# A change to a kernel

A Trainium2 kernel in Tile. Each change is traced through the code before it is run; then its result is given, and at the end why.

## The inputs

From the reference program:

~~~python
D_MODEL = 1024
BATCH = 1
SEQ = 2048
DEPTH = 1
CONV_WIDTH = D_MODEL // 2
CONV_K = 3
RWKV_WIDTH = D_MODEL - CONV_WIDTH
HEAD_SIZE = 64
RWKV_HEADS = RWKV_WIDTH // HEAD_SIZE
D_DECAY_LORA = 64
D_AAA_LORA = 64
D_GATE_LORA = 128
D_FF = -(-8 * D_MODEL // (3 * 256)) * 256
N_MOD = 6
DEEPNORM_ALPHA = (2.0 * DEPTH) ** 0.25
DEEPNORM_BETA = (8.0 * DEPTH) ** -0.25
LN_EPS = 1e-5
GN_EPS = 64e-5
N_CONV_COLS = 3 * CONV_WIDTH
N_SHIFT_COLS = 3 * RWKV_WIDTH + D_DECAY_LORA + D_AAA_LORA + D_GATE_LORA
N_IN_COLS = N_CONV_COLS + N_SHIFT_COLS
kernel_name = "hymba_conv_rwkv7_deepnorm_adaln"
_drawn_inputs = setup_inputs
def setup_inputs(seed: int = 0) -> dict:
    key = jax.random.key(seed)
    ks = jax.random.split(key, 24)
    def nrm(k, shape, scale):
        return jax.random.normal(k, shape, jnp.float32) * scale
    L, D = DEPTH, D_MODEL
    return {
        "x": nrm(ks[0], (BATCH, SEQ, D), 1.0),
        "c": nrm(ks[1], (BATCH, D), 1.0),
        "w_mod": nrm(ks[2], (L, D, N_MOD * D), 0.1 * D ** -0.5),
        "b_mod": nrm(ks[3], (L, N_MOD * D), 0.02),
        "w_in": nrm(ks[4], (L, D, N_IN_COLS), D ** -0.5),
        "conv_w": nrm(ks[5], (L, CONV_K, CONV_WIDTH), CONV_K ** -0.5),
        "mu_shift": jax.random.uniform(ks[6], (L, N_SHIFT_COLS), jnp.float32),
        "w0": jax.random.uniform(ks[7], (L, RWKV_WIDTH), jnp.float32, -5.0, -1.0),
        "w_decay_up": nrm(ks[8], (L, D_DECAY_LORA, RWKV_WIDTH), 0.1 * D_DECAY_LORA ** -0.5),
        "a0": nrm(ks[9], (L, RWKV_WIDTH), 0.1),
        "a_up": nrm(ks[10], (L, D_AAA_LORA, RWKV_WIDTH), 0.1 * D_AAA_LORA ** -0.5),
        "g_up": nrm(ks[11], (L, D_GATE_LORA, RWKV_WIDTH), D_GATE_LORA ** -0.5),
        "k_k": 0.85 + nrm(ks[12], (L, RWKV_WIDTH), 0.02),
        "k_a": 1.0 + nrm(ks[13], (L, RWKV_WIDTH), 0.02),
        "r_k": nrm(ks[14], (L, RWKV_HEADS, HEAD_SIZE), 0.1),
        "lnx_g": 1.0 + nrm(ks[15], (L, RWKV_WIDTH), 0.02),
        "lnx_b": nrm(ks[16], (L, RWKV_WIDTH), 0.02),
        "w_out": nrm(ks[17], (L, D, D), DEEPNORM_BETA * D ** -0.5),
        "ln1_g": 1.0 + nrm(ks[18], (L, D), 0.02),
        "ln1_b": nrm(ks[19], (L, D), 0.02),
        "w_ffn_in": nrm(ks[20], (L, D, 2 * D_FF), D ** -0.5),
        "w_ffn_out": nrm(ks[21], (L, D_FF, D), DEEPNORM_BETA * D_FF ** -0.5),
        "ln2_g": 1.0 + nrm(ks[22], (L, D), 0.02),
        "ln2_b": nrm(ks[23], (L, D), 0.02),
    }
def setup_inputs(seed=0):
    import zlib
    import numpy as np
    out = dict(_drawn_inputs(seed))
    spreads = {}
    factors = {'w_decay_up': 8.0,
     'a0': 7.069,
     'a_up': 7.212,
     'k_k': 32.986,
     'k_a': 8.0,
     'lnx_g': 23.344,
     'lnx_b': 24.348,
     'ln1_g': 2.793,
     'ln1_b': 2.72,
     'ln2_g': 7.95,
     'ln2_b': 8.219}
    for name, (base, spread) in spreads.items():
        noise = np.random.default_rng([zlib.crc32(name.encode()), seed]).standard_normal(out[name].shape)
        drawn = base * np.exp(spread * noise) if base else spread * noise
        out[name] = __import__('jax').numpy.asarray(drawn.astype(out[name].dtype))
    for name, factor in factors.items():
        out[name] = (out[name] * factor).astype(out[name].dtype)
    return out
~~~

## The kernel

This version passes the check below. Parts that the changes do not touch are left out, as marked.

~~~python
import collections
import functools
import itertools
import math
from contextlib import ExitStack
import concourse.bass as bass
import concourse.tile as tile
from concourse import mybir
from concourse._compat import with_exitstack
F32 = mybir.dt.float32
F32R = mybir.dt.float32r
AF = mybir.ActivationFunctionType
ALU = mybir.AluOpType
AX = mybir.AxisListType
PSUM = bass.MemoryType.PSUM
DRAM = bass.MemoryType.DRAM
P = 128
D = 1024
KT = D // P
S = 2048
DFF = 2816
FT = DFF // P
FK = FT // 2
FFS = [k + h * FK for k in range(FK) for h in range(2)]
NQ = 4
QT = S // NQ
C = 64
NC_Q = QT // C
NHP = 4
HB = 16
HT = 1024
FB = 2
MMB, RBB = 3, 2
ORDER = (
# ... lines 35 to 39 left out
FIRST = 8
AHEAD = 3
MOD_AT = {(0, 3): (2,), (1, 0): (3,), (1, 1): (4,), (1, 2): (5,)}
D_SS, D_B, D_SC, D_PQ, D_U, D_S, D_X, D_PT, D_G = 3.5, 6.0, 4.0, 34.0, 1.7, 1.85, 1.2, 12.0, 2.5
MM = 0.216
ALPHA = 2.0 ** 0.25
LN_EPS = 1e-5
GN_EPS = 64e-5
KAPPA = 0.5 * math.exp(-0.5)
V_W0, V_A0, V_KK, V_KA, V_RK, V_LG, V_LB = 0, 4, 8, 12, 16, 20, 24
V_MU = 28
V_CW = 42
V_LN1G, V_LN1B = 54, 62
V_BMOD = 70
NV = 118
K_ID, K_BLK, K_MASK, K_RST = 0, 128, 256, 512
NK = 1024
class Interleave:
    def __init__(self):
        self.now, self.tasks = 0.0, []
    def spawn(self, task):
        self.tasks.append([self.now, None, task])
    def side(self):
        for t in self.tasks:
            if t[0] <= self.now and (t[1] is None or t[1]()):
                try:
                    cost, wait, *cond = next(t[2])
                except StopIteration:
                    self.tasks.remove(t)
                    return True
                self.now += cost
                t[0], t[1] = self.now + wait, cond[0] if cond else None
                return True
        return False
    def __call__(self, stream):
        more = True
        while more or self.tasks:
            if self.side():
                continue
            cost = next(stream, 0) if more else None
            if cost == 0:
                more = False
            elif cost is not None:
                self.now += cost
            elif self.tasks and not self.side():
                self.now = min(t[0] for t in self.tasks if t[0] > self.now)
@with_exitstack
def kernel_body(
    ctx: ExitStack,
    tc: tile.TileContext,
    xT: bass.AP,
# ... lines 91 to 100 left out
    wfo: bass.AP,
    rows: bass.AP,
    cst: bass.AP,
    ginit: bass.AP,
    out: bass.AP,
    dbg=None,
):
    nc = tc.nc
    act, dve, pool, pe = nc.scalar, nc.vector, nc.gpsimd, nc.tensor
    load = nc.sync.dma_start
    const = ctx.enter_context(tc.tile_pool(name="const", bufs=1))
    dram = ctx.enter_context(tc.tile_pool(name="dram", bufs=1, space=DRAM))
    psum = ctx.enter_context(tc.tile_pool(name="psum", bufs=1, space=PSUM))
    yT = dram.tile([KT, P, S], F32, name="yT")
    h2d = dram.tile([KT, P, S], F32, name="h2d")
    xhd = dram.tile([S, D], F32, name="xhd")
    gtd = dram.tile([D], F32, name="gtd")
    fd = dram.tile([S // HT, 7, FK, P, 512], F32, name="fd")
    vecs = const.tile([P, NV], F32, name="vecs")
    load(out=vecs, in_=vec)
    cs = const.tile([P, KT], F32, name="cs")
    load(out=cs, in_=cT)
    kst = const.tile([P, NK], F32, name="kst")
# ... lines 124 to 127 left out
    ones = const.tile([P, P], F32, name="ones")
    dve.memset(ones, 1.0)
    nhalf = const.tile([P, 16], F32, name="nhalf")
    dve.memset(nhalf, -0.5)
    pmod = const.tile([P, 40], F32, name="pmod")
    sh1, sc1p, gt1p, sh2, sc2 = (pmod[:, 8 * i:8 * i + 8] for i in range(5))
    s_c = const.tile([P, KT], F32, name="s_c")
    th_c = const.tile([P, KT], F32, name="th_c")
# ... lines 136 to 138 left out
    def mm_tile(name):
        return psum.tile([P, 512], F32, tag="mm", name=name, bufs=MMB)
    def mod_sum(j, acc):
        for kt in range(KT):
            for n in range(2):
                ns = slice(n * 512, (n + 1) * 512)
                w = lnp.tile([P, 512], F32, tag="xr", name=f"wm{j}_{kt}_{n}", bufs=2)
                load(out=w, in_=wmod2[j - 2, kt, :, ns])
                if kt == 0:
                    dve.tensor_scalar(acc[:, ns], w, s_c[:, 0:1], None, ALU.mult)
                else:
                    dve.scalar_tensor_tensor(out=acc[:, ns], in0=w, scalar=s_c[:, kt:kt + 1], in1=acc[:, ns],
                                             op0=ALU.mult, op1=ALU.add)
    def mod_cols(j, acc):
        ps = mm_tile(f"psm{j}")
        for n in range(KT):
            pe.matmul(ps[:, n:n + 1], acc[:, n * P:(n + 1) * P], ones[:, 0:1], start=True, stop=True)
        dve.tensor_tensor(out=pmod[:, j * 8:j * 8 + 8], in0=ps[:, :KT],
                          in1=vecs[:, V_BMOD + j * 8:V_BMOD + j * 8 + 8], op=ALU.add)
    def mod_row(acc, bpool):
        for n in range(2):
            ns = slice(n * 512, (n + 1) * 512)
            ps = mm_tile(f"psm5_{n}")
            pe.matmul(ps, ones, acc[:, ns], start=True, stop=True)
            br = bpool.tile([1, 512], F32, tag="cg", name=f"br{n}", bufs=1)
            load(out=br, in_=rows[4, ns].unsqueeze(0))
            dve.scalar_tensor_tensor(out=br, in0=ps[0:1, :], scalar=1.0, in1=br, op0=ALU.add, op1=ALU.add)
            load(out=gtd[ns].unsqueeze(0), in_=br)
    def split(hi, lo, raw, lo_eng=None):
        act.copy(out=hi, in_=raw)
        (lo_eng or pool).tensor_sub(lo, raw, hi)
    def mm3(ps, lh, ll, rh, rl, start, stop):
        pe.matmul(ps, lh, rh, start=start, stop=False)
        pe.matmul(ps, lh, rl, start=False, stop=False)
        pe.matmul(ps, ll, rh, start=False, stop=stop)
    wp = ctx.enter_context(tc.tile_pool(name="wp", bufs=1))
    hp_ = ctx.enter_context(tc.tile_pool(name="hp", bufs=1))
    lnp = ctx.enter_context(tc.tile_pool(name="lnp", bufs=1))
    s2 = const.tile([P, 8], F32, name="s2")
    b2 = const.tile([P, 8], F32, name="b2")
    def f512(tag, name, bufs, dt=F32):
        return wp.tile([P, 512], dt, tag=tag, name=name, bufs=bufs)
    def half_weight(src, name):
        raw = f512("raw", "r" + name, 3)
        load(out=raw, in_=src)
        wh = f512("wh", "h" + name, 4, F32R)
        wl = f512("wl", "l" + name, 4, F32R)
        split(wh, wl, raw)
        return wh, wl
    def dense(mov, *tiles):
        pss = [mm_tile("d" + name) for _, name in tiles]
        for h in range(2):
            ws = [half_weight(w[:, 4 * h:4 * h + 4, :].rearrange("p k c -> p (k c)"), f"{name}_{h}")
                  for w, name in tiles]
            for k in range(4):
                kk, ks = 4 * h + k, slice(k * P, (k + 1) * P)
                for ps, (wh, wl) in zip(pss, ws):
                    for i, (l, r) in enumerate(((wh, mov[kk][0]), (wh, mov[kk][1]), (wl, mov[kk][0]))):
                        pe.matmul(ps, l[:, ks], r, start=kk == 0 and i == 0, stop=kk == KT - 1 and i == 2)
                        yield MM
        return pss
    def hpair(name):
        return [hp_.tile([P, QT], F32R, tag="hT", name=name + x, bufs=HB) for x in "hl"]
    def temp(name):
        return hp_.tile([P, 512], F32, tag="hT", name=name, bufs=HB)
    def norm_stats(z, u):
        st = lnp.tile([P, 2, 6], F32, tag="st", name="st" + u, bufs=2)
        for n in range(2):
            dve.bn_stats(out=st[:, n, :], in_=z[:, n * 512:(n + 1) * 512])
        return norm_scale(st, u)
    def norm_scale(st, u):
        mv = lnp.tile([P, 2], F32, tag="mv", name="mv" + u, bufs=2)
        dve.bn_aggr(out=mv, in_=st)
        rs = lnp.tile([P, 2], F32, tag="rs", name="rs" + u, bufs=2)
        pool.tensor_scalar(rs[:, 0:1], mv[:, 1:2], LN_EPS, None, ALU.add)
        pool.tensor_tensor(out=rs[:, 0:1], in0=rs[:, 0:1], in1=nhalf[:, 0:1], op=ALU.pow)
        dve.scalar_tensor_tensor(out=rs[:, 1:2], in0=mv[:, 0:1], scalar=-1.0, in1=rs[:, 0:1],
                                 op0=ALU.mult, op1=ALU.mult)
        return rs
    def out_proj(q, spawn):
        qs = slice(q * QT, (q + 1) * QT)
        ys = []
        for k in range(KT):
            raw = lnp.tile([P, QT], F32, tag="xr", name=f"yr{q}_{k}", bufs=2)
            load(out=raw, in_=yT[k, :, qs])
            hi, lo = hpair(f"y{q}_{k}")
            split(hi, lo, raw, dve)
            ys.append((hi, lo))
        xz = lnp.tile([P, 4, D], F32, tag="xz", name=f"xz{q}", bufs=1)
        load(out=xz, in_=x[qs, :].rearrange("(a p) d -> p a d", p=P))
        def add(n, mt):
            yield 0, 1.2
            pst = psum.tile([P, 4, P], F32, tag="rb", bufs=RBB, name=f"mtt{q}_{n}")
            for a in range(4):
                pe.transpose(pst[:, a, :], mt[:, a * P:(a + 1) * P], ident)
            xs = xz[:, :, n * P:(n + 1) * P]
            dve.scalar_tensor_tensor(out=xs, in0=xs, scalar=ALPHA, in1=pst, op0=ALU.mult, op1=ALU.add)
            yield 0.45, 0
        def norm():
            yield 0, 3.0
            for a in range(4):
                z = xz[:, a, :]
                rs = norm_stats(z, f"a{q}_{a}")
                act.activation(z, z, AF.Identity, scale=rs[:, 0:1], bias=rs[:, 1:2])
                t0 = q * QT + a * P
                load(out=xhd[t0:t0 + P, :], in_=z)
                hb = lnp.tile([P, KT, P], F32, tag="hb", name=f"hb{q}_{a}", bufs=1)
                yield 0, 5.0 if a else 7.0
                for n in range(2):
                    ps = psum.tile([P, 4, P], F32, tag="rb", bufs=RBB, name=f"ht{q}_{a}_{n}")
                    for i in range(4):
                        k = 4 * n + i
                        pe.transpose(ps[:, i, :], z[:, k * P:(k + 1) * P], ident)
                    for i in range(4):
                        k = 4 * n + i
                        act.activation(hb[:, k, :], ps[:, i, :], AF.Identity, scale=s2[:, k:k + 1],
                                       bias=b2[:, k:k + 1])
                    yield 0.45, 1.0
                load(out=h2d[:, :, t0:t0 + P].rearrange("k p t -> p k t"), in_=hb)
        for ns in ((0, 1), (2,), (3,), (4,), (5,), (6, 7)):
            pss = yield from dense(ys, *((wout[n], f"o{q}_{n}") for n in ns))
            for n, ps in zip(ns, pss):
                mt = lnp.tile([P, QT], F32, tag="mt", name=f"mt{q}_{n}", bufs=1)
                act.activation(mt, ps, AF.Identity, scale=gt1p[:, n:n + 1])
                spawn(add(n, mt))
        spawn(norm())
    with ExitStack() as ph1:
        rw = ph1.enter_context(tc.tile_pool(name="rw", bufs=1))
        dsc = ph1.enter_context(tc.tile_pool(name="dsc", bufs=1, space=DRAM))
        def first_mods():
            macc = lnp.tile([P, 4, D], F32, tag="xz", name="macc0", bufs=1)
            slots = (("ST", 2, rw), ("ST", 2, rw), ("Ns", 1, rw), ("BK", 1, rw), ("VS", 2, rw), ("VS", 2, rw),
                     ("hb", 1, lnp))
            def loads():
                for i in range(2 * KT):
                    if i < 3:
                        w = macc[:, 1 + i, :]
                    else:
                        tag, bufs, pool_ = slots[(i - 3) % len(slots)]
                        w = pool_.tile([P, KT * P], F32, tag=tag, name=f"wm0_{i}", bufs=bufs)
                    load(out=w, in_=wmod1[1 - i % 2, i // 2])
                    yield w
            left = loads()
            ws = [next(left) for _ in range(4)]
            yield
            for n in range(KT):
                ws += itertools.islice(left, max(0, FIRST - len(ws)))
                ps = mm_tile(f"psm0_{n}")
                acc = macc[:, 0, n * P:(n + 1) * P]
                for j in (1, 0):
                    w = ws.pop(0)
                    acc = macc[:, 0, n * P:(n + 1) * P] if j else rw.tile([P, P], F32, tag="Xs", name=f"acc{n}", bufs=2)
                    for kt in range(KT):
# ... lines 292 to 294 left out
                        elif kt == 0:
                            dve.tensor_scalar(acc, wk, sk, None, ALU.mult)
                        else:
                            dve.scalar_tensor_tensor(out=acc, in0=wk, scalar=sk, in1=acc, op0=ALU.mult, op1=ALU.add)
                    if j or n % 2:
# ... lines 300 to 309 left out
        omu = rw.tile([P, 14], F32, name="omu")
        dve.tensor_scalar(omu, vecs[:, V_MU:V_MU + 14], -1.0, 1.0, ALU.mult, ALU.add)
        mu = vecs[:, V_MU:V_MU + 14]
        hvec = rw.tile([P, 24], F32, name="hvec")
# ... lines 314 to 321 left out
        uph = rw.tile([P, 512], F32R, name="uph")
        upl = rw.tile([P, 512], F32R, name="upl")
        gu = rw.tile([P, 512], F32, name="gu")
        carry = rw.tile([P, 14], F32, name="carry")
        dve.memset(carry, 0.0)
        zcar = rw.tile([P, 4, 2], F32, name="zcar")
        dve.memset(zcar, 0.0)
        Sst = [rw.tile([P, C], F32, name=f"Sst{i}") for i in range(NHP)]
        for i in range(NHP):
            pool.memset(Sst[i], 0.0)
        Az = rw.tile([P, NC_Q, 2, C], F32, name="Az")
        pool.memset(Az, 0.0)
        Rzs = [rw.tile([P, NC_Q, 2, C], F32, name=f"Rz{i}") for i in range(2)]
        for i in range(2):
            pool.memset(Rzs[i], 0.0)
        Gfs = [rw.tile([P, NC_Q, C], F32, name=f"Gf{i}") for i in range(2)]
        Gds = [dsc.tile([4, NC_Q, 32, 32], F32, name=f"Gd{i}") for i in range(2)]
        for i in range(2):
            pool.memset(Gfs[i], 0.0)
        def late_loads():
            load(out=kst, in_=cst)
            raw = f512("raw", "upraw", 3)
            load(out=raw, in_=wup)
            split(uph, upl, raw)
            load(out=gu, in_=gup)
            for i in range(2):
                load(out=Gds[i].rearrange("b c s t -> (b c s) t").rearrange("(p a) t -> p (a t)", p=P),
                     in_=Gfs[i][:, 0:4, :])
        def t2k(tag, name, bufs=1, dt=F32):
            return rw.tile([P, QT], dt, tag=tag, name=name, bufs=bufs)
        def shifted(ps, i, o):
            a = t2k("A", "A", 1)
            act.activation(a, ps, AF.Identity, scale=omu[:, i:i + 1])
            m = mu[:, i:i + 1]
            dve.scalar_tensor_tensor(out=o[:, 1:QT], in0=ps[:, 0:QT - 1], scalar=m, in1=a[:, 1:QT],
                                     op0=ALU.mult, op1=ALU.add)
            dve.scalar_tensor_tensor(out=o[:, 0:1], in0=carry[:, i:i + 1], scalar=m, in1=a[:, 0:1],
                                     op0=ALU.mult, op1=ALU.add)
            act.copy(out=carry[:, i:i + 1], in_=ps[:, QT - 1:QT])
        def c3(ap):
            return ap.rearrange("p (c t) -> p c t", t=C)
        def unit(n, q, hp, r, kx, vx, lo):
            u = f"{q}_{hp}"
            th, tl, sg = lo
            def until(what, i):
                return lambda: i < 0 or (what, i) in done
# ... lines 368 to 389 left out
            pss = psum.tile([P, NC_Q], F32, tag="rb", bufs=RBB, name="ss" + u)
# ... lines 391 to 394 left out
            rn2 = rw.tile([P, NC_Q], F32, tag="rn2", name="rn2" + u, bufs=3)
# ... lines 396 to 400 left out
            BK = rw.tile([P, NC_Q, 2 * C], F32, tag="BK", name="BK" + u, bufs=1)
# ... lines 402 to 417 left out
            Pc = rw.tile([P, NC_Q, C + 1], F32, tag="Pc", name="Pc" + u, bufs=2)
# ... lines 419 to 426 left out
            VS = rw.tile([P, 2, NC_Q + 1, C], F32, tag="VS", name="VS" + u, bufs=2)
            for c4 in range(NC_Q // 4):
                ps = psum.tile([P, 4, P], F32, tag="rb", bufs=RBB, name=f"pv{u}_{c4}")
# ... lines 430 to 436 left out
            def slot(h, c):
                return NC_Q if h == 0 and c == 0 else c
            ST = rw.tile([P, NC_Q, 2, 2, C], F32, tag="ST", name="ST" + u, bufs=2)
            for c2 in range(NC_Q // 2):
                ps = psum.tile([P, 2, 2, 2, C], F32, tag="rb", bufs=RBB, name=f"sc{u}_{c2}")
                for ci in range(2):
                    c = 2 * c2 + ci
                    for i, z in enumerate((Az, Rz)):
                        pe.matmul(ps[:, ci, i].rearrange("p h t -> p (h t)"), BK[:, c, :],
                                  z[:, c].rearrange("p h t -> p (h t)"), start=True, stop=True)
# ... lines 447 to 452 left out
            for c4 in range(NC_Q // 4):
                BT = rw.tile([P, 4, 2 * C], F32, tag="BT", name=f"BT{u}_{c4}", bufs=4)
                BTs.append(BT)
                ps = psum.tile([P, 4, P], F32, tag="rb", bufs=RBB, name=f"bt{u}_{c4}")
# ... lines 457 to 462 left out
            Np = rw.tile([P, NC_Q, C], F32, tag="Np", name="Np" + u, bufs=1)
# ... lines 464 to 471 left out
            Nd = dsc.tile([4, NC_Q, 32, 32], F32, tag="Nd", name="Nd" + u, bufs=2)
# ... lines 473 to 477 left out
            Ns = rw.tile([P, 1024], F32, tag="Ns", name="Ns" + u, bufs=1)
# ... lines 479 to 481 left out
            G = rw.tile([P, 384], F32, tag="G", name="G" + u, bufs=1)
# ... lines 483 to 485 left out
            prs = [rw.tile([P, 512], F32, tag="pr", name=f"pr{u}_{i}", bufs=2) for i in range(2)]
            def dots(*terms):
                vs = []
                for pr, (_, i0, i1) in zip(prs, terms):
                    shape = list(i0.shape)[1:]
                    v = pr[:, :math.prod(shape)]
                    v = v.rearrange("p (j k) -> p j k", k=shape[-1]) if len(shape) == 2 else \
                        v.rearrange("p (j t k) -> p j t k", k=shape[-1], t=shape[1])
                    dve.tensor_tensor(out=v, in0=i0, in1=i1, op=ALU.mult)
                    vs.append(v)
                for v, (o, _, _) in zip(vs, terms):
                    dve.tensor_reduce(out=o, in_=v, axis=AX.X, op=ALU.add)
# ... lines 498 to 501 left out
            T = rw.tile([P, 4, 16], F32, tag="T", name="T" + u, bufs=1)
# ... lines 503 to 512 left out
            GT = rw.tile([P, NC_Q, 32], F32, tag="G", name="GT" + u, bufs=1)
            dve.transpose(out=GT, in_=Gf[:, :, 0:32])
            yield 0, D_PQ
            Q = rw.tile([P, NC_Q, 32], F32, tag="pr", name="Q" + u, bufs=2)
            psq = psum.tile([P, NC_Q, 32], F32, tag="sv", name="pq" + u, bufs=1)
# ... lines 518 to 526 left out
            psg = psum.tile([P, NC_Q, 32], F32, tag="sv", name="pg" + u, bufs=1)
# ... lines 528 to 541 left out
            psY = psum.tile([P, NC_Q // 2, 2, C], F32, tag="y", name="y" + u, bufs=1)
            for c in range(NC_Q):
                psX = psum.tile([P, C], F32, tag="ch", name=f"x{u}_{c}", bufs=1)
                for h in range(2):
                    pe.matmul(psX[h * 64:h * 64 + 64, :], ST[:, c, 0, h, :], VS[:, h, slot(h, c), :], start=True, stop=True)
                Xs = rw.tile([P, C], F32, tag="Xs", name=f"xs{u}_{c}", bufs=2)
                dve.tensor_copy(Xs, psX)
                VU = rw.tile([P, 2, C], F32, tag="VU", name=f"VU{u}_{c}", bufs=4)
# ... lines 550 to 552 left out
                psU = psum.tile([P, C], F32, tag="ch", name=f"u{u}_{c}", bufs=1)
# ... lines 554 to 558 left out
                SP = rw.tile([P, C], F32, tag="SP", name=f"sp{u}_{c}", bufs=2)
# ... lines 560 to 563 left out
                psS = psum.tile([P, C], F32, tag="ch", name=f"s{u}_{c}", bufs=1)
# ... lines 565 to 585 left out
            ms = rw.tile([P, NC_Q], F32, tag="ms", name="ms" + u, bufs=2)
            dve.tensor_reduce(out=ms, in_=y8, axis=AX.X, op=ALU.add)
            pool.tensor_scalar(ms, ms, -1.0 / C, None, ALU.mult)
            yc = rw.tile([P, NC_Q, C], F32, tag="yc", name="yc" + u, bufs=1)
            dve.tensor_tensor(out=yc, in0=y8, in1=ms.unsqueeze(2).to_broadcast([P, NC_Q, C]), op=ALU.add)
            ysq = rw.tile([P, NC_Q, C], F32, tag="yo", name="ysq" + u, bufs=1)
            act.activation(ysq, yc, AF.Square)
            vs = rw.tile([P, NC_Q], F32, tag="vs", name="vs" + u, bufs=2)
# ... lines 594 to 598 left out
            psT = psum.tile([P, 4, P], F32, tag="sv", name="pt" + u, bufs=1)
# ... lines 600 to 606 left out
            psG = psum.tile([P, 512], F32, tag="sv", name="g" + u, bufs=1)
# ... lines 608 to 613 left out
        def conv(q, g, hT):
            psc, = yield from dense(hT, (win[4 + g], f"{q}_{4 + g}"))
            cg = t2k("cg", f"cg{q}_{g}")
            act.copy(out=cg, in_=psc)
            psu, = yield from dense(hT, (win[8 + g], f"{q}_{8 + g}"))
            z = rw.tile([P, QT + 2], F32, tag="z", name=f"z{q}_{g}", bufs=1)
            pool.tensor_copy(z[:, 0:2], zcar[:, g, :])
# ... lines 621 to 626 left out
            dve.scalar_tensor_tensor(out=t, in0=z[:, 2:QT + 2], scalar=w[2], in1=t, op0=ALU.mult, op1=ALU.add)
            psb, = yield from dense(hT, (win[g], f"{q}_{g}"))
            dve.tensor_tensor(out=t, in0=t, in1=psb, op=ALU.mult)
            load(out=yT[g, :, q * QT:(q + 1) * QT], in_=t)
        class Inputs:
            def __init__(self, q, before=None):
                self.q, self.before, self.got = q, before, []
            def __getitem__(self, k):
                while len(self.got) <= (min(k + 1, KT - 1) if self.before else k):
                    self.make(len(self.got))
                return self.got[k]
            def make(self, k):
                q = self.q
# ... lines 640 to 642 left out
                else:
                    xr = lnp.tile([P, QT], F32, tag="xr", name=f"xr{q}_{k}", bufs=2)
# ... lines 645 to 647 left out
                if self.before:
                    act.activation(xr, xr, AF.Identity, scale=sc1p[:, k:k + 1], bias=sh1[:, k:k + 1])
                    pool.tensor_sub(hl, xr, hh)
                else:
                    dve.tensor_scalar(xr, xr, sc1p[:, k:k + 1], sh1[:, k:k + 1], ALU.mult, ALU.add)
                    dve.tensor_sub(hl, xr, hh)
                self.got.append((hh, hl))
        def low_rank(q, hT):
            ps, ps2 = yield from dense(hT, (win[24], f"{q}_24"), (win[25], f"{q}_25"))
            t1 = t2k("r", f"lr{q}")
            shifted(ps, 12, t1)
# ... lines 659 to 667 left out
        def rkv(q, hp, hT, lo):
            n = NHP * q + hp
            u = f"{q}_{hp}"
            ps, = yield from dense(hT, (win[12 + hp], f"{q}_{12 + hp}"))
            r = t2k("r", "r" + u)
            shifted(ps, hp, r)
            ps, = yield from dense(hT, (win[16 + hp], f"{q}_{16 + hp}"))
            kx = t2k("k", "k" + u)
            shifted(ps, 4 + hp, kx)
            ps, = yield from dense(hT, (win[20 + hp], f"{q}_{20 + hp}"))
            vx = rw.tile([P, QT + C], F32, tag="v", name="v" + u, bufs=1)
            shifted(ps, 8 + hp, vx[:, 0:QT])
            pool.tensor_copy(vx[:, QT:QT + C], vx[:, 0:C])
            spawn(unit(n, q, hp, r, kx, vx, lo))
        def finish_mod(macc):
            for j in (2, 3, 4):
                mod_cols(j, macc[:, j - 2, :])
            mod_row(macc[:, 3, :], rw)
            dve.tensor_scalar(gt1p, gt1p, 1.0, None, ALU.add)
            dve.scalar_tensor_tensor(out=s2, in0=sc2, scalar=1.0, in1=vecs[:, V_LN1G:V_LN1G + 8],
                                     op0=ALU.add, op1=ALU.mult)
            dve.scalar_tensor_tensor(out=b2, in0=sc2, scalar=1.0, in1=vecs[:, V_LN1B:V_LN1B + 8],
                                     op0=ALU.add, op1=ALU.mult)
            dve.tensor_tensor(out=b2, in0=b2, in1=sh2, op=ALU.add)
            yield 2.5
        def stream():
            for q in range(NQ):
                hT = Inputs(q, None if q else mods)
                lo = yield from low_rank(q, hT)
                if q == 0:
                    macc = lnp.tile([P, 4, D], F32, tag="xz", name="macc1", bufs=1)
                todo = list(ORDER[q])
                while todo:
                    at = 0
                    while todo[at][0] == "u" and not ready(NHP * q + int(todo[at][1])):
                        at = next((j for j, x in enumerate(todo) if x[0] == "c"), None)
                        if at is None:
                            yield None
                            at = 0
                    kind, i = todo.pop(at)
                    i = int(i)
                    if kind == "u":
                        for j in MOD_AT.get((q, i), ()):
                            mod_sum(j, macc[:, j - 2, :])
                        yield from rkv(q, i, hT, lo)
                    elif kind == "c":
                        yield from conv(q, i, hT)
                    elif kind == "f":
                        yield from finish_mod(macc)
                    else:
                        yield from out_proj(i, spawn)
        def ready(n):
            return n == 0 or ("prep", n - 1) in done
        done = set()
        with tc.manual_schedule(engines={mybir.EngineType.PE}):
            run = Interleave()
            spawn = run.spawn
            run(stream())
    PRODS = (
        (3, ("11",), ("12", "-22")),
# ... lines 728 to 733 left out
    )
    def plus_minus(out, blocks, terms, eng=None):
        a, b = terms
        (eng or dve).tensor_tensor(out=out, in0=blocks[a], in1=blocks[b.lstrip("-")],
                                   op=ALU.subtract if b[0] == "-" else ALU.add)
    def combine(blocks, terms, hi, lo, out, lo_eng):
        if len(terms) == 1:
            t = blocks[terms[0]]
        else:
            t = out()
            plus_minus(t, blocks, terms)
        split(hi, lo, t, lo_eng)
        return hi, lo
    def gather(c, i, ps, t, u):
        def add(b, in0, in1, op=ALU.add):
            if (b, t) not in c:
                c[b, t] = temp(f"c{b}{u}")
            dve.tensor_tensor(out=c[b, t], in0=in0, in1=in1, op=op)
        if i in (3, 4):
            b = "22" if i == 3 else "21"
            c[b, t] = temp(f"c{b}{u}")
            act.copy(out=c[b, t], in_=ps)
        if i == 5:
            add("12", ps, c["22", t])
        elif i == 1:
            add("22", ps, c["22", t])
            add("11", c["22", t], c["12", t], ALU.subtract)
        elif i in (4, 7):
            add("11", ps, c["11", t])
        elif i == 2:
            add("21", ps, c["21", t])
            add("22", c["22", t], ps, ALU.subtract)
        elif i == 6:
            add("22", ps, c["22", t])
    banks = itertools.cycle((("mm", MMB), ("rb", RBB), ("ch", 1), ("mm", MMB), ("rb", RBB), ("sv", 1),
                             ("mm", MMB), ("y", 1)))
    def bank(name):
        tag, bufs = next(banks)
        return psum.tile([P, 512], F32, tag=tag, name=name, bufs=bufs)
    with ExitStack() as ph2:
        fa = ph2.enter_context(tc.tile_pool(name="fa", bufs=1, reuse_waits="tile"))
        U = {}
        def cycle(*makers):
            it = itertools.cycle(makers)
            return lambda: next(it)()
        def moving(half):
            def operand(i, k, terms, raws, n):
                hi, lo = [fa.tile([P, 512], F32R, tag=f"h2{i}", name=f"u{x}{half}_{i}_{k}", bufs=8) for x in "hl"]
                U[half, i, k] = combine(raws, terms, hi, lo, sums, (dve, pool)[n % 2])
            def fetch(t, name, k):
                kk, n = 4 * (int(name[0]) - 1) + k, int(name[1]) - 1
                t0 = half * HT + n * 512
                load(out=t, in_=h2d[kk, :, t0:t0 + 512])
                return t
            def own():
                return fa.tile([P, 512], F32, tag="us", name=f"us{half}", bufs=1)
            names = ("12", "22", "11", "21")
            hb = lnp.tile([P, 2, 512], F32, tag="hb", name=f"bh{half}", bufs=1)
            if half == 0:
                sums = cycle(lambda: hb[:, 0, :], lambda: hb[:, 1, :], own)
                for k in range(4):
                    raws = {}
                    for b in names:
                        t = (lnp.tile([P, 512], F32, tag="xr", name=f"b{k}_{b}", bufs=2) if b == "21" else
                             fa.tile([P, 512], F32, tag="rawx", name=f"b{k}_{b}", bufs=4))
                        raws[b] = fetch(t, b, k)
                    for n, (i, _, terms) in enumerate(PRODS):
                        operand(i, k, terms, raws, n + k)
                return
            xz = lnp.tile([P, 4, D], F32, tag="xz", name="bz", bufs=1)
            slots = [xz[:, i // 2, i % 2 * 512:(i % 2 + 1) * 512] for i in range(8)] + [hb[:, 0, :], hb[:, 1, :]]
            slots += [lnp.tile([P, 512], F32, tag="xr", name=f"bx{i}", bufs=2) for i in range(2)]
            slots += [temp(f"bt{i}") for i in range(4)]
            sums = cycle(lambda: temp("us"), own)
            raws = {k: {} for k in range(4)}
            for b in names:
                for k in range(4):
                    raws[k][b] = fetch(slots.pop(0), b, k)
            yield
            for i, _, terms in PRODS:
                for k in range(4):
                    operand(i, k, terms, raws[k], k)
                yield
        def weights():
            for half in range(S // HT):
                for ff in FFS:
                    u = f"{half}_{ff}"
                    raws = {}
                    for b in ("11", "12", "22", "21"):
                        raws[b] = (f512("raw", f"w{u}_{b}", 3) if b[0] == "1" else
                                   fa.tile([P, 512], F32, tag="rawx", name=f"w{u}_{b}", bufs=4))
                        h = int(b[1]) - 1
                        load(out=raws[b],
                             in_=wfi[(int(b[0]) - 1) * FT + ff][:, 4 * h:4 * h + 4, :].rearrange("p k c -> p (k c)"))
                    for i, terms, _ in PRODS:
                        yield combine(raws, terms, f512("wh", f"wh{u}_{i}", 4, F32R), f512("wl", f"wl{u}_{i}", 4, F32R),
                                      lambda: temp(f"ws{u}_{i}"), pool)
        def ffn_in():
            for _ in moving(0):
                pass
            todo = weights()
            got = list(itertools.islice(todo, AHEAD))
            for half in range(S // HT):
                F = {}
                for ff in FFS:
                    u = f"{half}_{ff}"
                    M, c = {}, {}
                    after = moving(half + 1) if ff == FFS[-1] and half + 1 < S // HT else iter(())
                    next(after, None)
                    for i, _, _ in PRODS:
                        got += itertools.islice(todo, 1)
                        wh, wl = got.pop(0)
                        M[i] = bank(f"f{u}_{i}")
                        for k in range(4):
                            ks = slice(k * P, (k + 1) * P)
                            mm3(M[i], wh[:, ks], wl[:, ks], *U[half, i, k], k == 0, k == 3)
                            yield 3 * MM
                        next(after, None)
                        gather(c, i, M[i], 0, u)
                    for n in range(HT // 512):
                        g, up = c[f"1{n + 1}", 0], c[f"2{n + 1}", 0]
                        th = temp(f"th{u}_{n}")
                        act.activation(th, g, AF.Tanh, scale=0.5)
                        dve.scalar_tensor_tensor(out=th, in0=th, scalar=1.0, in1=g, op0=ALU.add, op1=ALU.mult)
                        dve.scalar_tensor_tensor(out=th, in0=th, scalar=0.5, in1=up, op0=ALU.mult, op1=ALU.mult)
                        F[f"{n + 1}{1 + ff // FK}"] = th
                    if ff >= FK:
                        k = ff - FK
                        for i, terms, _ in PRODS:
                            if len(terms) == 1:
                                t = F[terms[0]]
                            else:
                                t = temp(f"fs{half}_{i}_{k}")
                                plus_minus(t, F, terms)
                            load(out=fd[half, i - 1, k], in_=t)
        with tc.manual_schedule(engines={mybir.EngineType.PE}):
            run = Interleave()
            def stream2():
                yield from out_proj(NQ - 1, run.spawn)
                yield from ffn_in()
            run(stream2())
    with ExitStack() as ph3:
        fo = ph3.enter_context(tc.tile_pool(name="fo", bufs=1, reuse_waits="tile"))
        rws = lnp.tile([P, 4, D], F32, tag="xz", name="rws", bufs=1)
        gt2, ag, ab, g2 = (rws[:, i, :] for i in range(4))
        b2r = lnp.tile([P, D], F32, tag="hb", name="b2r", bufs=1)
        load(out=gt2, in_=gtd.partition_broadcast(P))
        for i, t in enumerate((ag, ab, g2, b2r)):
            load(out=t, in_=rows[i].partition_broadcast(P))
        pool.tensor_scalar(rws[:, 1:3, :], rws[:, 1:3, :], ALPHA, None, ALU.mult)
        def residual(c, half, b, t):
            t0, ms = half * HT + (int(b[0]) - 1) * 512 + t * P, slice((int(b[1]) - 1) * 512, int(b[1]) * 512)
            r = lnp.tile([P, 512], F32, tag="xr", name=f"r{half}_{b}_{t}", bufs=2)
            load(out=r, in_=xhd[t0:t0 + P, ms])
            pool.tensor_tensor(out=r, in0=r, in1=ag[:, ms], op=ALU.mult)
            pool.tensor_tensor(out=r, in0=r, in1=ab[:, ms], op=ALU.add)
            dve.tensor_tensor(out=c[b, t], in0=c[b, t], in1=r, op=ALU.add)
        stats = {}
        def stat(c, half, b, t):
            if (half, b[0], t) not in stats:
                stats[half, b[0], t] = fo.tile([P, 2, 6], F32, tag="st2", name=f"st{half}_{b}_{t}", bufs=5)
            dve.bn_stats(out=stats[half, b[0], t][:, int(b[1]) - 1, :], in_=c[b, t])
        def norm(c, half, a, t):
            t0 = half * HT + (int(a) - 1) * 512 + t * P
            rs = norm_scale(stats[half, a, t], f"b{half}_{a}_{t}")
            for m in range(2):
                ms = slice(m * 512, (m + 1) * 512)
                z = c.pop((f"{a}{m + 1}", t))
                act.activation(z, z, AF.Identity, scale=rs[:, 0:1], bias=rs[:, 1:2])
                dve.tensor_tensor(out=z, in0=z, in1=g2[:, ms], op=ALU.mult)
                (dve if m and half == S // HT - 1 else pool).tensor_tensor(out=z, in0=z, in1=b2r[:, ms], op=ALU.add)
                load(out=out[0, t0:t0 + P, ms], in_=z)
        W = {}
        def weight(b, k):
            if (b, k) not in W:
                ms = slice((int(b[1]) - 1) * 512, int(b[1]) * 512)
                w = W[b, k] = fo.tile([P, 512], F32, tag="w", name=f"w{b}_{k}", bufs=4 * FK)
                load(out=w, in_=wfo[FK * (int(b[0]) - 1) + k, :, ms])
                (pool if b in ("12", "21") else dve).tensor_tensor(out=w, in0=w, in1=gt2[:, ms], op=ALU.mult)
            return W[b, k]
        steps = [(half, p, k) for half in range(S // HT) for p in range(7) for k in range(FK)]
        def f_loads():
            for half, p, k in steps:
                i = PRODS[p][0]
                f = fo.tile([P, 512], F32, tag="fr", name=f"fr{half}_{i}_{k}", bufs=6)
                load(out=f, in_=fd[half, i - 1, k])
                yield f
        def w_loads():
            for _, p, k in steps:
                names = [b.lstrip("-") for b in PRODS[p][2]]
                yield {b: weight(b, k) for b in names}
        def operands():
            fs, ws, blocks = f_loads(), w_loads(), []
            got = list(itertools.islice(fs, 3))
            for half, p, k in steps:
                got += itertools.islice(fs, 1)
                f = got.pop(0)
                i, _, terms = PRODS[p]
                u = f"{half}_{i}_{k}"
                fh = fo.tile([P, 512], F32R, tag="fh", name="fh" + u, bufs=4)
                fl = fo.tile([P, 512], F32R, tag="fl", name="fl" + u, bufs=4)
                split(fh, fl, f, dve)
                t = fo.tile([P, 512], F32, tag="ws", name="ws" + u, bufs=2) if len(terms) == 2 else None
                blocks += itertools.islice(ws, 4 - len(blocks))
                yield fh, fl, *combine(blocks.pop(0), terms, f512("wh", "oh" + u, 4, F32R),
                                       f512("wl", "ol" + u, 4, F32R), lambda: t, pool)
        todo = operands()
        got = list(itertools.islice(todo, AHEAD))
        c, M, later = ({}, {}), {}, collections.deque()
        for n, (half, p, k) in enumerate(steps):
            got += itertools.islice(todo, 1)
            fh, fl, wh, wl = got.pop(0)
            i = PRODS[p][0]
            if k == 0:
                M[i] = [psum.tile([P, 512], F32, tag=tag, name=f"o{half}_{i}_{t}", bufs=bufs) for t, (tag, bufs) in
                        enumerate(((("mm", MMB),) * 3 + (("ch", 1),), (("rb", RBB),) * 2 + (("sv", 1), ("y", 1)))[p % 2])]
            for t in range(4):
                ts = slice(t * P, (t + 1) * P)
                mm3(M[i][t], fh[:, ts], fl[:, ts], wh, wl, k == 0, k == FK - 1)
            if later and n % 2:
                for f in later.popleft():
                    f()
            if k < FK - 1:
                continue
            for t in range(4):
# ... lines 959 to 971 left out
def _arrays(inp):
    import numpy as np
    def c(a):
        return np.ascontiguousarray(a)
# ... lines 976 to 999 left out
    return dict(
# ... lines 1001 to 1011 left out
        wfo=c(inp["w_ffn_out"][0].reshape(FT, P, D)),
        rows=c(np.stack([inp["ln1_g"][0], inp["ln1_b"][0], inp["ln2_g"][0], inp["ln2_b"][0], b_mod[5]])),
        cst=cst,
        ginit=ginit,
    )
_OUTS = [((1, S, D), "float32")]
def kernel(**inputs):
    import numpy as _np
    import concourse.bacc as _bacc
    import concourse.tile as _tile
    from concourse import mybir as _mybir
    from concourse.bass_utils import run_bass_kernel_spmd as _run
    nc = _bacc.Bacc("TRN2", target_bir_lowering=False, num_devices=1)
    arrays, args = {}, []
    for name, a in _arrays(inputs).items():
        arrays[f"in_{name}_dram"] = a
        args.append(nc.dram_tensor(f"in_{name}_dram", a.shape, _mybir.dt.from_np(a.dtype), kind="ExternalInput").ap())
    for i, (shape, dtype) in enumerate(_OUTS):
        dt = _mybir.dt.from_np(_np.dtype(dtype))
        args.append(nc.dram_tensor(f"out_{i}_dram", shape, dt, kind="ExternalOutput").ap())
    with _tile.TileContext(nc, schedule_with_timeline_sim=True) as tc:
        kernel_body(tc, *args)
    r = _run(nc, [arrays], core_ids=[0])
    got = tuple(r.results[0][f"out_{i}_dram"] for i in range(len(_OUTS)))
    return got[0]
~~~

## The check

Each version is built for the chip and then run in the instruction-level simulator with its race detector on. The run must end, and the outputs must be finite and agree with the reference within bounds. A version can fail by a data race, a semaphore race, a deadlock, NaN or inf, wrong values, a read of memory that it has not written, or a refusal by the build. The simulator fills memory that was never written with NaN and refuses most reads of bytes that still belong to an earlier tile. Tile gives a tile its slot at its first write; tiles of one tag take their slots in the order in which the code first writes them, while other ready work may be reordered; a deadlock over slots is found when the kernel is built.

## Change 1, to the kernel above

~~~diff
--- before.py
+++ after.py
@@ -202,7 +202,7 @@
     def temp(name):
         return hp_.tile([P, 512], F32, tag="hT", name=name, bufs=HB)
     def norm_stats(z, u):
-        st = lnp.tile([P, 2, 6], F32, tag="st", name="st" + u, bufs=2)
+        st = lnp.tile([P, 2, 6], F32, tag="st", name="st" + u, bufs=5)
         for n in range(2):
             dve.bn_stats(out=st[:, n, :], in_=z[:, n * 512:(n + 1) * 512])
         return norm_scale(st, u)
@@ -850,6 +850,10 @@
                             yield 3 * MM
                         next(after, None)
                         gather(c, i, M[i], 0, u)
+                    if half and ff == FFS[2]:
+                        late_rows()
+                    if half and ff == FFS[-1]:
+                        got3.extend(itertools.islice(todo3, AHEAD))
                     for n in range(HT // 512):
                         g, up = c[f"1{n + 1}", 0], c[f"2{n + 1}", 0]
                         th = temp(f"th{u}_{n}")
@@ -866,32 +870,26 @@
                                 t = temp(f"fs{half}_{i}_{k}")
                                 plus_minus(t, F, terms)
                             load(out=fd[half, i - 1, k], in_=t)
-        with tc.manual_schedule(engines={mybir.EngineType.PE}):
-            run = Interleave()
-            def stream2():
-                yield from out_proj(NQ - 1, run.spawn)
-                yield from ffn_in()
-            run(stream2())
-    with ExitStack() as ph3:
-        fo = ph3.enter_context(tc.tile_pool(name="fo", bufs=1, reuse_waits="tile"))
-        rws = lnp.tile([P, 4, D], F32, tag="xz", name="rws", bufs=1)
-        gt2, ag, ab, g2 = (rws[:, i, :] for i in range(4))
-        b2r = lnp.tile([P, D], F32, tag="hb", name="b2r", bufs=1)
-        load(out=gt2, in_=gtd.partition_broadcast(P))
-        for i, t in enumerate((ag, ab, g2, b2r)):
-            load(out=t, in_=rows[i].partition_broadcast(P))
-        pool.tensor_scalar(rws[:, 1:3, :], rws[:, 1:3, :], ALPHA, None, ALU.mult)
+        rw3 = []
+        def late_rows():
+            rws = lnp.tile([P, 4, D], F32, tag="xz", name="rws", bufs=1)
+            b2r = lnp.tile([P, D], F32, tag="hb", name="b2r", bufs=1)
+            rw3.extend([rws[:, i, :] for i in range(4)] + [b2r])
+            load(out=rws[:, 0, :], in_=gtd.partition_broadcast(P))
+            for i in range(4):
+                load(out=rw3[1 + i], in_=rows[i].partition_broadcast(P))
+            pool.tensor_scalar(rws[:, 1:3, :], rws[:, 1:3, :], ALPHA, None, ALU.mult)
         def residual(c, half, b, t):
             t0, ms = half * HT + (int(b[0]) - 1) * 512 + t * P, slice((int(b[1]) - 1) * 512, int(b[1]) * 512)
             r = lnp.tile([P, 512], F32, tag="xr", name=f"r{half}_{b}_{t}", bufs=2)
             load(out=r, in_=xhd[t0:t0 + P, ms])
-            pool.tensor_tensor(out=r, in0=r, in1=ag[:, ms], op=ALU.mult)
-            pool.tensor_tensor(out=r, in0=r, in1=ab[:, ms], op=ALU.add)
+            pool.tensor_tensor(out=r, in0=r, in1=rw3[1][:, ms], op=ALU.mult)
+            pool.tensor_tensor(out=r, in0=r, in1=rw3[2][:, ms], op=ALU.add)
             dve.tensor_tensor(out=c[b, t], in0=c[b, t], in1=r, op=ALU.add)
         stats = {}
         def stat(c, half, b, t):
             if (half, b[0], t) not in stats:
-                stats[half, b[0], t] = fo.tile([P, 2, 6], F32, tag="st2", name=f"st{half}_{b}_{t}", bufs=5)
+                stats[half, b[0], t] = lnp.tile([P, 2, 6], F32, tag="st", name=f"st{half}_{b}_{t}", bufs=5)
             dve.bn_stats(out=stats[half, b[0], t][:, int(b[1]) - 1, :], in_=c[b, t])
         def norm(c, half, a, t):
             t0 = half * HT + (int(a) - 1) * 512 + t * P
@@ -900,22 +898,23 @@
                 ms = slice(m * 512, (m + 1) * 512)
                 z = c.pop((f"{a}{m + 1}", t))
                 act.activation(z, z, AF.Identity, scale=rs[:, 0:1], bias=rs[:, 1:2])
-                dve.tensor_tensor(out=z, in0=z, in1=g2[:, ms], op=ALU.mult)
-                (dve if m and half == S // HT - 1 else pool).tensor_tensor(out=z, in0=z, in1=b2r[:, ms], op=ALU.add)
+                dve.tensor_tensor(out=z, in0=z, in1=rw3[3][:, ms], op=ALU.mult)
+                (dve if m and half == S // HT - 1 else pool).tensor_tensor(out=z, in0=z, in1=rw3[4][:, ms], op=ALU.add)
                 load(out=out[0, t0:t0 + P, ms], in_=z)
         W = {}
         def weight(b, k):
             if (b, k) not in W:
                 ms = slice((int(b[1]) - 1) * 512, int(b[1]) * 512)
-                w = W[b, k] = fo.tile([P, 512], F32, tag="w", name=f"w{b}_{k}", bufs=4 * FK)
+                tag = "h2" + "1472265"[len(W) // 8]
+                w = W[b, k] = fa.tile([P, 512], F32, tag=tag, name=f"w{b}_{k}", bufs=8)
                 load(out=w, in_=wfo[FK * (int(b[0]) - 1) + k, :, ms])
-                (pool if b in ("12", "21") else dve).tensor_tensor(out=w, in0=w, in1=gt2[:, ms], op=ALU.mult)
+                (pool if b in ("12", "21") else dve).tensor_tensor(out=w, in0=w, in1=rw3[0][:, ms], op=ALU.mult)
             return W[b, k]
         steps = [(half, p, k) for half in range(S // HT) for p in range(7) for k in range(FK)]
         def f_loads():
             for half, p, k in steps:
                 i = PRODS[p][0]
-                f = fo.tile([P, 512], F32, tag="fr", name=f"fr{half}_{i}_{k}", bufs=6)
+                f = fa.tile([P, 512], F32, tag="rawx", name=f"fr{half}_{i}_{k}", bufs=4)
                 load(out=f, in_=fd[half, i - 1, k])
                 yield f
         def w_loads():
@@ -924,25 +923,33 @@
                 yield {b: weight(b, k) for b in names}
         def operands():
             fs, ws, blocks = f_loads(), w_loads(), []
-            got = list(itertools.islice(fs, 3))
+            got = list(itertools.islice(fs, 2))
             for half, p, k in steps:
                 got += itertools.islice(fs, 1)
                 f = got.pop(0)
                 i, _, terms = PRODS[p]
                 u = f"{half}_{i}_{k}"
-                fh = fo.tile([P, 512], F32R, tag="fh", name="fh" + u, bufs=4)
-                fl = fo.tile([P, 512], F32R, tag="fl", name="fl" + u, bufs=4)
+                fh = fa.tile([P, 512], F32R, tag="h23", name="fh" + u, bufs=8)
+                fl = fa.tile([P, 512], F32R, tag="h23", name="fl" + u, bufs=8)
                 split(fh, fl, f, dve)
-                t = fo.tile([P, 512], F32, tag="ws", name="ws" + u, bufs=2) if len(terms) == 2 else None
+                t = None
+                if len(terms) == 2:
+                    t = (lnp.tile([P, 512], F32, tag="mt", name="ws" + u, bufs=1) if k % 2 else
+                         fa.tile([P, 512], F32, tag="us", name="ws" + u, bufs=1))
                 blocks += itertools.islice(ws, 4 - len(blocks))
                 yield fh, fl, *combine(blocks.pop(0), terms, f512("wh", "oh" + u, 4, F32R),
                                        f512("wl", "ol" + u, 4, F32R), lambda: t, pool)
-        todo = operands()
-        got = list(itertools.islice(todo, AHEAD))
+        with tc.manual_schedule(engines={mybir.EngineType.PE}):
+            run = Interleave()
+            todo3, got3 = operands(), []
+            def stream2():
+                yield from out_proj(NQ - 1, run.spawn)
+                yield from ffn_in()
+            run(stream2())
         c, M, later = ({}, {}), {}, collections.deque()
         for n, (half, p, k) in enumerate(steps):
-            got += itertools.islice(todo, 1)
-            fh, fl, wh, wl = got.pop(0)
+            got3 += itertools.islice(todo3, 1)
+            fh, fl, wh, wl = got3.pop(0)
             i = PRODS[p][0]
             if k == 0:
                 M[i] = [psum.tile([P, 512], F32, tag=tag, name=f"o{half}_{i}_{t}", bufs=bufs) for t, (tag, bufs) in
~~~

### Trace

1. The hunks, in order.
 - `norm_stats`: tag "st" in `lnp` goes from 2 to 5 buffers.
 - `ffn_in`: half 1 calls `late_rows()` at `FFS[2]` and `got3.extend(...)` at `FFS[-1]`.
 - Pool `fo` and its tags w, fr, fh, fl, ws, st2 go away. `ph2` and pool `fa` stay open to the end.
 - `late_rows` writes `rws` (tag xz) and `b2r` (tag hb), and readers go through `rw3`.
 - `stat` uses lnp "st".
 - `weight` uses fa tags "h2" + `"1472265"[len(W) // 8]`, bufs=8.
 - `f_loads` uses "rawx", 4 buffers, with a prefetch of 2.
 - `fh`, `fl` use "h23", 8 buffers. `ws` uses "mt" or "us", 1 buffer each.
 - The manual schedule is moved below the generators, and the final loop uses `got3`, `todo3`.

2. Tag "st": the tile is [P, 2, 6] F32, 48 bytes a partition, padded a little, so three more slots are small. `fo`, with 44 + 6 + 8 + 2 tiles of 2048 bytes, is gone, while `fa` was already allocated. The space needed after ph2 shrinks. No space question remains.

3. Names. `late_rows`, `todo3`, `got3` and `rw3` are closures used only when `run(stream2())` executes, and each is bound before that line. `rw3` gets five entries: `rws[:, 0..3, :]` and `b2r`. Index 0 is loaded from `gtd`, and 1 to 4 from `rows[0..3]`; the old order `gt2, ag, ab, g2, b2r` matches indices 0, 1, 2, 3, 4. ALPHA is applied to `rws[:, 1:3, :]`, as before. The first reader, `weight`, runs at `FFS[-1]`, after `late_rows` at `FFS[2]`. `gtd` is written by `mod_row`, far earlier. All read bytes have a writer.

4. Does `late_rows` take xz or hb too early? The previous xz tile is "bz", written by `moving(1)` at half 0's last ff. That generator yields once after the fetches and once after each product. One `next(after)` plus seven in the loop finish all seven products, so the last reads of bz and of "bh1" come before half 1 begins in code order. Both slots can be released by half 1's third ff. Nothing blocks there.

5. The prefetch at half 1, `FFS[-1]`, sits after the loop over the seven products. By then every `mm3` on `U[1, i, k]` is emitted, and `weights()` has been drained: its 2*22*7 items are pulled three ahead and one per product. Tiles in rawx and wh/wl therefore get their first writes after all ffn_in weights. `fr0_3_0` reads `fd[0, 2, 0]`, which half 0 stored. The remaining half 1 stores to `fd` follow this prefetch in code, but it touches only `fd[0]`. The DRAM order is consistent.

6. "rawx": 4 slots and three loads in hand at most (`got` of 2 plus 1), each released after its split. "h23": `fh` and `fl` take 2 slots a step, and 8 slots hold 4 steps. `got3` holds AHEAD = 3 plus 1, which equals the former 4 + 4. Each step's matmuls free a pair before the fifth pair is needed. Tags us and mt with one buffer each serialise sums only: the sum is read by `split` in the same call. No cycle arises from these.

7. The W tiles. `W[b, k]` is cached and never remade: `if (b, k) not in W`. `steps` runs over both halves, so half 1 calls `weight` again with the same keys and `combine` reads the same tiles. Every W tile therefore has its last read in half 1. Formerly tag "w" had `bufs=4 * FK` = 44 slots, one for each tile (4 blocks times 11 k). The new tags must also hold 44 live tiles at once.

8. Slots by hand. `tag` is computed before the new entry is stored; the right-hand `len(W)` is 0 for the first tile.
 - Tiles 0 to 7: index 0, '1', h21.
 - Tiles 8 to 15: index 1, '4', h24.
 - Tiles 16 to 23: index 2, '7', h27.
 - Tiles 24 to 31: index 3, '2', h22.
 - Tiles 32 to 39: index 4, '2', h22 again.
 - Tiles 40 to 43: index 5, '6', h26.

 Index 6, '5', is never reached. Tag h22 thus receives 16 W tiles with 8 slots, after the eight `U[1, 2, k]` tiles whose matmuls are finished. Tags h21, h24, h27 and h26 never exceed 8.

9. Can tiles 24 to 31 be released before tile 32 is written? Tile gives tile 32 a slot at its first write, the `load(out=w, ...)`, which needs one of tiles 24 to 31 to be finished with. Each of those is read again in half 1, at `combine(blocks.pop(0), ...)`, in a split or a plus_minus. That combine writes a "wh" tile in half 1; "wh" has 4 slots and is first written in code order, so the half 0 "wh" tile made from tile 32 must come first. That one needs tile 32's load. The ring is: tile 32's load, the release of some tile 24 to 31, a half 1 combine, the half 0 combine from tile 32, tile 32's load. Every member is fixed by printed lines, and reordering of ready work cannot break it, since none of its members becomes ready.

10. Does the count really reach 33? Most PRODS lines are left out (728 to 733). The first product already uses blocks 12 and 22, which is 22 tiles, and block 11 or 21 adds 11 each. Any third block gives 33 tiles, so number 32 exists. The third PRODS field also names the blocks for `moving`, which fetches all four, and the output needs all of `w_ffn_out`, so 44 tiles are expected. The request for tile 32 comes within half 0's products.

11. Could it show differently, as stale data in place of a wait? A slot is given only after the earlier tile's release, which depends on all its accessors, so the allocator waits rather than overwriting. `reuse_waits="tile"` is a pool option whose printed use does not remove that condition. The weighing: other new accesses (rw3, rawx, h23, us, st) close, and the doubled '2' in `"1472265"` makes h22 hold 16 tiles that all stay live. The forecast is a slot deadlock, found when the kernel is built.

Verdict before the run: it deadlocks (chance of passing: 3 in 100).

### Result

The version deadlocked.

~~~text
DeadlockException: Deadlock detected!
Tile r0_11_1_23762 (needed by I-23763, InstDMACopy from kernel.py::885) is waiting for a slot of tag 'xr' of pool 'lnp' (bufs=2); all of that tag's slots are held by r0_11_0_23698, r0_12_0_23703.
Tile w11_10_23473 (needed by I-23474, InstDMACopy from kernel.py::910) is waiting for a slot of tag 'h22' of pool 'fa' (bufs=8); all of that tag's slots are held by w11_2_23246, w11_3_23272, w11_4_23299, w11_5_23326, w11_6_23361, w11_7_23392, w11_8_23419, w11_9_23446.
Tile fh0_4_3_23669 (needed by I-23671, InstTensorCopy from kernel.py::168) is waiting for a slot of tag 'h23' of pool 'fa' (bufs=8); all of that tag's slots are held by fh0_1_10_23549, fh0_4_0_23576, fh0_4_1_23603, fh0_4_2_23630, fl0_1_10_23550, fl0_4_0_23577, fl0_4_1_23604, fl0_4_2_23631.
Tile fr0_4_7_23735 (needed by I-23736, InstDMACopy from kernel.py::918) is waiting for a slot of tag 'rawx' of pool 'fa' (bufs=4); all of that tag's slots are held by fr0_4_3_23601, fr0_4_4_23628, fr0_4_5_23667, fr0_4_6_23708.
If the tiles on a line above must be live at the same time, raise bufs= for their tag or give some of them another tag.
  line 1039, in kernel: with _tile.TileContext(nc, schedule_with_timeline_sim=True) as tc:
~~~

## Trying a fix

Steps 8 and 9 found it. The message shows w11_10 waiting for h22 while w11_2 to w11_9 hold its 8 slots: tiles 32 and 24 to 31. The xr, h23 and rawx lines stall behind the same load. The repeated '2' must go.

~~~diff
--- before.py
+++ after.py
@@ -906,5 +906,5 @@
             if (b, k) not in W:
                 ms = slice((int(b[1]) - 1) * 512, int(b[1]) * 512)
-                tag = "h2" + "1472265"[len(W) // 8]
+                tag = "h2" + "147265"[len(W) // 8]
                 w = W[b, k] = fa.tile([P, 512], F32, tag=tag, name=f"w{b}_{k}", bufs=8)
                 load(out=w, in_=wfo[FK * (int(b[0]) - 1) + k, :, ms])
~~~

The 44 weight tiles now fall 8, 8, 8, 8, 8 and 4 on h21, h24, h27, h22, h26 and h25. Each tag already has 8 slots, and its last operands belong to finished ffn_in products; h23 stays with fh and fl, and no space is added. What remains is a fault that the first one hid, such as in the single us and mt buffers or the xr residuals over left-out lines, which seems unlikely. Chance of passing: 88 in 100.

The patched version passed the check.

The run confirms that the build completes and the outputs agree once h22 receives only eight weight tiles; the patched version was not run on a chip. The patch cures the fault and gives up no part of the change. It also bears out the reading that the `xr`, `h23` and `rawx` lines stalled behind the same load, which for `xr` was a guess over left-out lines.

## Why change 1 failed

By the check's rules, a tile takes its slot at its first write and tiles of one tag are first written in code order. By the trace, a slot is free only after every accessor of the earlier tile. A cached tile read again in half 1 therefore keeps its slot through half 0. Before the change, tag `w` had `bufs=4 * FK`, one slot for each tile, so no weight load waited for another weight tile's slot.

On a chip. The build stops while the instructions are being ordered, so no program exists and nothing reaches a chip.

The trace in hindsight. The forecast of the trace was right, by the true cause. Steps 7 to 9 decided it: the slot table by hand, the 44 live tiles and the ring through `wh`.

Step 2 is false where it says "The space needed after ph2 shrinks": `fa` holds 56 + 4 + 1 = 61 tiles of 2048 bytes against 60 in `fo`, so it grows by about 2 KiB. This did not affect the outcome. Step 3 is false where it says that the names are "used only when `run(stream2())` executes": the final loop also uses `got3` and `todo3`, but only after that line, so its conclusion that each is bound in time stands.

Step 10 leaned on the left-out `PRODS` lines; the message settles that the 33rd tile is requested in half 0. The patched version passes with the new uses of rawx, h23, us, mt and st unchanged, which settles that they do not deadlock.

To carry over. When cached tiles that live across a whole loop are spread over borrowed tags by an index string, write out which tile numbers each tag receives and compare the live count with its `bufs`; a repeated digit doubles the load on one tag.
